# A change to a kernel

A Trainium2 kernel in raw Bass. Each change is traced through the code before it is run; then its result is given, and at the end why.

## The inputs

From the reference program:

~~~python
D_MODEL = 1024
BATCH = 1
SEQ = 2048
DEPTH = 1
D_LRU = D_MODEL // 2
D_CM = D_MODEL - D_LRU
D_MIX = D_LRU + D_CM
LRU_HEADS = 8
LRU_HEAD_DIM = D_LRU // LRU_HEADS
CM_GROUPS = 8
CONV_SHORT = 4
CONV_LONG = 31
LRU_C = 8.0
D_FF = ((8 * D_MODEL + 3 * 256 - 1) // (3 * 256)) * 256
D_IN = 2 * D_LRU + 2 * D_CM
EPS = 1e-6
kernel_name = "hymba_style_rglru_conformer_hybrid"
_drawn_inputs = setup_inputs
def setup_inputs(seed: int = 0) -> dict:
    key = jax.random.key(seed)
    ks = jax.random.split(key, 24)
    f32 = jnp.float32
    def nrm(k, shape, fan_in, scale=1.0):
        return jax.random.normal(k, shape, f32) * (scale * fan_in ** -0.5)
    def gain(k, shape):
        return 1.0 + 0.05 * jax.random.normal(k, shape, f32)
    def bias(k, shape):
        return 0.02 * jax.random.normal(k, shape, f32)
    u = jax.random.uniform(ks[9], (DEPTH, D_LRU), f32, 0.9, 0.999)
    a0 = u ** (1.0 / LRU_C)
    lru_lambda = jnp.log(a0) - jnp.log1p(-a0)
    return {
        "x": jax.random.normal(ks[0], (BATCH, SEQ, D_MODEL), f32),
        "norm_mix": gain(ks[1], (DEPTH, D_MODEL)),
        "w_in": nrm(ks[2], (DEPTH, D_MODEL, D_IN), D_MODEL),
        "conv4_w": nrm(ks[3], (DEPTH, CONV_SHORT, D_LRU), CONV_SHORT),
        "conv4_b": bias(ks[4], (DEPTH, D_LRU)),
        "gate_a_w": nrm(ks[5], (DEPTH, LRU_HEADS, LRU_HEAD_DIM, LRU_HEAD_DIM), LRU_HEAD_DIM),
        "gate_a_b": bias(ks[6], (DEPTH, D_LRU)),
        "gate_x_w": nrm(ks[7], (DEPTH, LRU_HEADS, LRU_HEAD_DIM, LRU_HEAD_DIM), LRU_HEAD_DIM),
        "gate_x_b": bias(ks[8], (DEPTH, D_LRU)),
        "lru_lambda": lru_lambda,
        "dw31_w": nrm(ks[10], (DEPTH, CONV_LONG, D_CM), CONV_LONG),
        "dw31_b": bias(ks[11], (DEPTH, D_CM)),
        "cm_ln_g": gain(ks[12], (DEPTH, D_CM)),
        "cm_ln_b": bias(ks[13], (DEPTH, D_CM)),
        "out_norm_lru": gain(ks[14], (DEPTH, D_LRU)),
        "out_norm_cm": gain(ks[15], (DEPTH, D_CM)),
        "w_out": nrm(ks[16], (DEPTH, D_MIX, D_MODEL), D_MIX, 0.5),
        "norm_ffn": gain(ks[17], (DEPTH, D_MODEL)),
        "w_gate": nrm(ks[18], (DEPTH, D_MODEL, D_FF), D_MODEL),
        "w_up": nrm(ks[19], (DEPTH, D_MODEL, D_FF), D_MODEL),
        "w_down": nrm(ks[20], (DEPTH, D_FF, D_MODEL), D_FF, 0.5),
        "norm_final": gain(ks[21], (D_MODEL,)),
    }
def setup_inputs(seed=0):
    import zlib
    import numpy as np
    out = dict(_drawn_inputs(seed))
    spreads = {}
    factors = {'gate_a_b': 8.0,
     'gate_x_b': 8.0,
     'dw31_b': 4.316,
     'cm_ln_g': 2.988,
     'cm_ln_b': 8.0,
     'out_norm_lru': 4.092,
     'out_norm_cm': 3.473,
     'norm_ffn': 3.088}
    for name, (base, spread) in spreads.items():
        noise = np.random.default_rng([zlib.crc32(name.encode()), seed]).standard_normal(out[name].shape)
        drawn = base * np.exp(spread * noise) if base else spread * noise
        out[name] = __import__('jax').numpy.asarray(drawn.astype(out[name].dtype))
    for name, factor in factors.items():
        out[name] = (out[name] * factor).astype(out[name].dtype)
    return out
~~~

## The kernel

This version passes the check below. Parts that the changes do not touch are left out, as marked.

~~~python
from contextlib import ExitStack
import concourse.bass as bass
from concourse import mybir
ALU = mybir.AluOpType
ACT = mybir.ActivationFunctionType
F32 = mybir.dt.float32
F32R = mybir.dt.float32r
BF16 = mybir.dt.bfloat16
P = 128
TILE = 512
KIB = 1024
EPS = 1e-6
LRU_C = 8.0
SCRATCH = 1024
def hybrid_block(nc, x, norm_mix, w_in, conv4_w, conv4_b, gate_a_w, gate_a_b, gate_x_w, gate_x_b,
                 lru_lambda, dw31_w, dw31_b, cm_ln_g, cm_ln_b, out_norm_lru, out_norm_cm,
                 w_out, norm_ffn, w_gate, w_up, w_down, norm_final, out):
    S, D = x.shape[1], x.shape[2]
    CH = conv4_b.shape[1]
    NJ = CH // P
    KD = D // P
    F = w_gate.shape[2]
    TAPS4, TAPS31 = conv4_w.shape[1], dw31_w.shape[1]
    HALF = 2 * TILE
    NH = S // HALF
    NS = HALF // TILE
    NT = S // P
    TPH = HALF // P
    UNITS = NH * NJ
# ... lines 30 to 33 left out
    PAD4, PAD31 = TAPS4 - 1, TAPS31 - 1
# ... lines 35 to 42 left out
    R_DW, R_DWB = 0, TAPS31
# ... lines 44 to 52 left out
    with ExitStack() as ctx:
# ... lines 54 to 56 left out
        def sem(name):
            return ctx.enter_context(nc.semaphore(name))
        h_hi = at("h_hi", [P, KD, HALF], F32R, 0)
        h_lo = at("h_lo", [P, KD, HALF], F32R, 32 * KIB)
# ... lines 61 to 68 left out
        w_hi = [at(f"w_hi{s}", [P, 2, KD, P], F32R, (64 + 16 * s) * KIB) for s in range(2)]
        w_lo = [at(f"w_lo{s}", [P, 2, KD, P], F32R, (72 + 16 * s) * KIB) for s in range(2)]
        gel = [at(f"gel{s}", [P, HALF], F32, (96 + 4 * s) * KIB) for s in range(2)]
# ... lines 72 to 79 left out
        t_hi = [at(f"t_hi{s}", [P, KD, P], F32R, (128 + 8 * s) * KIB) for s in range(2)]
        t_lo = [at(f"t_lo{s}", [P, KD, P], F32R, (132 + 8 * s) * KIB) for s in range(2)]
        uw = at("uw", [P, HALF], F32, 144 * KIB)
        su = at("su", [P, HALF], F32, 148 * KIB)
        ib = at("ib", [P, HALF], F32, 152 * KIB)
        sg = at("sg", [P, HALF], F32, 156 * KIB)
        dst = [at(f"dst{s}", [P, HALF], F32, (160 + 4 * s) * KIB) for s in range(2)]
        y_raw = [at(f"y_raw{n}", [P, KD, P], F32, o * KIB) for n, o in enumerate((90, 112, 144, 148))]
        y_hi = [at(f"y_hi{n}", [P, KD, P], F32R, o * KIB) for n, o in enumerate((104, 120, 152, 160))]
        y_lo = [at(f"y_lo{n}", [P, KD, P], F32R, o * KIB) for n, o in enumerate((96, 124, 156, 164))]
        wd_raw = at("wd_raw", [P, 2, D], F32, 144 * KIB)
        act_gate = [at(f"act_gate{n}", [P, TILE], F32, (152 + 2 * n) * KIB) for n in range(4)]
        xt = [at(f"xt{s}", [P, D], F32, (168 + 4 * s) * KIB) for s in range(3)]
        gw_raw = at("gw_raw", [P, NJ, 2, P], F32, 180 * KIB)
        xl = at("xl", [P, HALF + 32], F32, 184 * KIB)
        glu = [at(f"glu{s}", [P, HALF + 32], F32, 184 * KIB + 4224 * (1 + s)) for s in range(2)]
        x2 = at("x2", [P, TPH, D], F32, 168 * KIB)
        nd = [at(f"nd{m}", [P, NJ, TILE], F32, o * KIB) for m, o in enumerate((168, 64, 144, 64))]
        nrs = [at(f"nrs{m}", [P, TILE], F32, o * KIB) for m, o in enumerate((176, 88, 94, 88))]
        ny = [at(f"ny{m}", [P, NJ, TILE], F32, o * KIB) for m, o in enumerate((200, 72, 152, 72))]
        nsq = [at(f"nsq{m}", [P, NJ, TILE], F32, o * KIB) for m, o in enumerate((208, 80, 160, 80))]
# ... lines 101 to 119 left out
        xh = small("xh", NJ * PAD4)
        gh = small("gh", NJ * PAD31)
        hl = small("hl", NJ)
        eps = small("eps", 1)
        assert base + o <= nc.sbuf_usable_end, (base, o)
# ... lines 125 to 131 stand in the diff
        ps = [b[:, :] for b in ps]
        f32 = lambda ap: ap.bitcast(F32)
        s_par = sem("par_loaded")
        s_gw = sem("gate_weights_loaded")
        s_gmix = sem("g_row_loaded")
# ... lines 137 to 141 left out
        s_dve = sem("dve_step")
# ... lines 143 to 154 left out
        s_pair = [sem(f"pair_done{b}") for b in range(4)]
        s_free = [sem(f"pair_free{b}") for b in range(4)]
        s_tap0 = sem("tap0_done")
        s_conv4 = sem("conv4_done")
        s_chi = sem("c_hi_ready")
# ... lines 160 to 166 stand in the diff
        s_root = sem("root_ready")
        s_a = sem("a_ready")
        s_ir = sem("i_ready")
        s_ic = sem("ic_done")
        s_sic = sem("sqrt_times_ic")
# ... lines 172 to 174 left out
        s_dst = [sem(f"d_stored{s}") for s in range(2)]
        s_yst = [sem(f"y_stored{s}") for s in range(2)]
        s_nld = [sem(f"norm_loaded{m}") for m in range(S // TILE)]
        s_fold = sem("chunks_summed")
        s_mean = sem("mean_done")
        s_dc = sem("centred")
# ... lines 181 to 192 left out
        s_yswst = [sem(f"swish_stored{m}") for m in range(S // TILE)]
# ... lines 194 to 211 left out
        s_h2ld = [sem(f"h2_reloaded{st}") for st in range(NS)]
        s_x2ld = sem("x2_reloaded")
        s_fstd = sem("final_std")
        s_o = sem("out_row_ready")
# ... lines 216 to 224 stand in the diff
        CONV4_AT_LAST, SCAN_AT_LAST = 9, 11
        NORM_STEP = {2: 2, 3: 5}
        TURN_FIRST = {(1, 0, 0): 0, (1, 0, 4): 1, (1, 1, 0): 2, (1, 1, 4): 3}
        TURN_REST = {(0, 0, 1): 4, (0, 0, 5): 5, (0, 1, 1): 6, (0, 1, 5): 7}
# ... lines 229 to 231 left out
        def aux_x(g):
            return g if g < TPH else g + NS * (NJ - 1)
        def aux_g(u, st):
            return (TPH if u < NJ - 1 else NT) + NS * u + st
# ... lines 236 to 241 left out
        AUX_USES = NT + NS * UNITS
        def turned(w):
            if w < TPH:
                return t_hi[w % 2], t_lo[w % 2], slice(0, P)
            return h2_hi, h2_lo, slice((w - TPH) * P, (w - TPH + 1) * P)
        def w_out_gain(k):
            return col(k % NJ, R_ONL if k < NJ else R_ONC)
        block = ctx.enter_context(nc.Block())
        @block.sync
        def _(sp_):
# ... lines 252 to 260 left out
                load_pair_from(q, w_in_r[:, :, c0:c0 + P], w_in_r[:, :, c0 + CH:c0 + CH + P])
            def load_x(g):
                if g >= 3:
                    sp_.wait_ge(s_aux_done[1], aux_x(g - 3) + 1)
# ... lines 265 to 271 stand in the diff
                sp_.wait_ge(s_fin, u + 1)
                sp_.dma_start(y_scr[j, :, h * HALF:(h + 1) * HALF], gel[u % 2][:, :]).then_inc(s_yst[u % 2], 16)
            load_x(0)
            sp_.dma_start(g_row[:, :], norm_mix.broadcast_to([P, D])).then_inc(s_gmix, 16)
# ... lines 276 to 278 left out
            rows = [(dw31_w[0], R_DW, TAPS31), (dw31_b, R_DWB, 1), (conv4_w[0], R_C4, TAPS4), (conv4_b, R_C4B, 1),
# ... lines 280 to 284 left out
            for g, w in enumerate((gate_a_w, gate_x_w)):
# ... lines 286 to 292 left out
            def load_norm(m):
                cols = slice(m * TILE, (m + 1) * TILE)
                sp_.dma_start(nd[m][:, :, :], d_scr[:, :, cols].rearrange("j p s -> p j s")).then_inc(s_nld[m], 16)
                sp_.dma_start(ny[m][:, :, :], y_scr[:, :, cols].rearrange("j p s -> p j s")).then_inc(s_nld[m], 16)
            def store_swish(m):
                cols = slice(m * TILE, (m + 1) * TILE)
                sp_.wait_ge(s_ysw, NJ * (m + 1))
                sp_.dma_start(d_scr[:, :, cols].rearrange("j p s -> p j s"), nd[m][:, :, :]).then_inc(s_yswst[m], 16)
            def units_stored(n):
                for s in range(2):
                    sp_.wait_ge(s_dst[s], 16 * n // 2)
# ... lines 304 to 310 left out
            def load_raw(q):
                if q < PPAIRS:
                    load_pair(q)
                elif q < PPAIRS + WOQ:
                    load_w_out(q - PPAIRS)
            def load_y(w):
                if w >= 2:
                    sp_.wait_ge(s_ylo, w - 1)
                cols = slice(w * P, (w + 1) * P)
                sp_.dma_start(y_raw[yb(w)][:, 0:NJ], y_scr[:, :, cols].rearrange("j p s -> p j s")).then_inc(s_yl[w % 2], 16)
                sp_.dma_start(y_raw[yb(w)][:, NJ:KD], d_scr[:, :, cols].rearrange("j p s -> p j s")).then_inc(s_yl[w % 2], 16)
# ... lines 322 to 328 left out
            def store_h2(w):
                cols = slice(w * P, (w + 1) * P)
# ... lines 331 to 333 left out
                sp_.dma_start(hhi_scr[:, :, cols], f32(t_hi[w % 2][:, :, :])).then_inc(s_h2st[w % 2], 16)
                sp_.dma_start(hlo_scr[:, :, cols], f32(t_lo[w % 2][:, :, :])).then_inc(s_h2st[w % 2], 16)
            load_raw(2)
            load_raw(3)
            for u in range(UNITS):
# ... lines 339 to 343 left out
                elif u == UNITS - 1:
                    sp_.wait_ge(s_pair[3], PPAIRS)
# ... lines 346 to 408 left out
            for h in range(NH):
# ... lines 410 to 421 left out
                if h + 1 < NH:
                    for st in range(NS):
                        cols = slice(st * TILE, (st + 1) * TILE)
                        sp_.wait_ge(s_pair[2 * st + 1], PPAIRS + 2 * FI * (h + 1))
                        sp_.dma_start(f32(h2_hi[:, :, cols]), hhi_scr[:, :, cols]).then_inc(s_h2ld[st], 16)
                        sp_.dma_start(f32(h2_lo[:, :, cols]), hlo_scr[:, :, cols]).then_inc(s_h2ld[st], 16)
# ... lines 428 to 436 left out
        def _(pool):
# ... lines 438 to 442 left out
            g.memset(xl[:, 0:PAD4], 0.0).then_inc(s_init, 1)
            g.memset(glu[0][:, 0:PAD31], 0.0).then_inc(s_init, 1)
            g.memset(glu[1][:, 0:PAD31], 0.0).then_inc(s_init, 1)
# ... lines 446 to 452 left out
            def output(u):
                pool.wait_ge(s_h, u + 1)
                g.tensor_tensor(gel[u % 2][:, :], gel[u % 2][:, :], cv[u % 2][:, :], ALU.mult).then_inc(s_fin, 1)
            split_lo(0)
            split_lo(1)
            def gated(u):
                h, j = divmod(u, NJ)
                s = u % 2
                for st in range(NS):
                    t = glu[s][:, PAD31 + st * TILE:PAD31 + (st + 1) * TILE]
                    pool.wait_ge(s_free[2 * st], 2 * u + 1)
                    pool.wait_ge(s_free[2 * st + 1], 2 * u + 1)
                    g.tensor_tensor(t, t, sg[:, st * TILE:(st + 1) * TILE], ALU.mult).then_inc(s_glu, 1)
                halo = gh[:, j * PAD31:(j + 1) * PAD31]
                if h == 0:
                    pool.wait_ge(s_glu, (NS + 1) * u + NS)
                    g.tensor_copy(halo, glu[s][:, HALF:HALF + PAD31]).then_inc(s_glu, 1)
                else:
                    pool.wait_ge(s_conv31, u - 1)
                    g.tensor_copy(glu[s][:, 0:PAD31], halo).then_inc(s_glu, 1)
            def gated_input(u):
                pool.wait_ge(s_ir, NS * (u + 1))
                pool.wait_ge(s_clo, u + 1)
                g.tensor_tensor(cv[u % 2][:, :], cv[u % 2][:, :], ib[:, :], ALU.mult).then_inc(s_ic, 1)
            def decay(u):
                pool.wait_ge(s_te, 2 * (u + 1))
                g.tensor_scalar(uw[:, :], uw[:, :], 1.0, None, ALU.add).then_inc(s_p, 1)
                pool.wait_ge(s_p, 2 * u + 1)
                g.tensor_tensor(uw[:, :], uw[:, :], su[:, :], ALU.mult).then_inc(s_p, 1)
                pool.wait_ge(s_p, 2 * u + 2)
                g.tensor_scalar(su[:, :], uw[:, :], -2.0, None, ALU.add).then_inc(s_q, 1)
                pool.wait_ge(s_q, 2 * u + 1)
                g.tensor_tensor(su[:, :], su[:, :], uw[:, :], ALU.mult).then_inc(s_q, 1)
            def scan_input(u):
                pool.wait_ge(s_root, u + 1)
                pool.wait_ge(s_ic, u + 1)
                g.tensor_tensor(su[:, :], su[:, :], cv[u % 2][:, :], ALU.mult).then_inc(s_sic, 1)
            def fold(m, what):
                into = ny[m] if what == "lru" else nsq[m]
# ... lines 492 to 494 left out
                g.tensor_tensor(into[:, 0:2], source[:, 0:2], source[:, 2:4], ALU.add).then_inc(s_fold, 1)
                pool.wait_ge(s_fold, folded(m, what) - 1)
                g.tensor_tensor(into[:, 0], into[:, 0], into[:, 1], ALU.add).then_inc(s_fold, 1)
# ... lines 498 to 523 left out
            pool.wait_ge(s_yst[0], 16 * UNITS // 2)
# ... lines 525 to 558 left out
        def _(act):
            a = nc.scalar
            steps = [0]
            def step(ins):
                steps[0] += 1
                ins.then_inc(s_act, 1)
                act.wait_ge(s_act, steps[0])
            def split_hi(q):
                act.wait_ge(s_w[q % 2], 32 * (q // 2 + 1))
                if q >= 2:
                    act.wait_ge(s_pair[3], q - 1)
                a.copy(w_hi[q % 2][:, :, :, :], w_raw[q % 2][:, :, :, :]).then_inc(s_whi, 1)
# ... lines 571 to 574 left out
            def x_hi(g):
                i = g % TPH
                for b in range(2):
                    act.wait_ge(s_aux_done[b], aux_x(g) + 1)
                    if g == TPH and b == 0:
                        act.wait_ge(s_pair[1], PPAIRS // NH)
                    if g == TPH + TPH // 2 and b == 0:
                        act.wait_ge(s_pair[3], PPAIRS // NH)
# ... lines 583 to 589 stand in the diff
            def squares_lru(m):
                act.wait_ge(s_nld[m], 32)
                a.activation(ny[m][:, :, :], ny[m][:, :, :], ACT.Square).then_inc(s_sqy, 1)
            def squares_cm(m):
                act.wait_ge(s_dc, m + 1)
                a.activation(nsq[m][:, :, :], nd[m][:, :, :], ACT.Square).then_inc(s_sq, 1)
            def norm_std(m, bank):
                act.wait_ge(s_var, m + 1)
                a.activation(nrs[m][:, :], ps[bank], ACT.Sqrt, bias=eps[:, 0:1]).then_inc(s_nstd, 1)
            def norm_rms_lru(m, bank):
                act.wait_ge(s_rm2, m + 1)
                a.activation(rms[:, 8 * m:8 * m + 8:2], ps[bank][:, 0:4], ACT.Sqrt, bias=eps[:, 0:1]).then_inc(s_rsty, 1)
            def norm_rms_cm(m, bank):
                act.wait_ge(s_rm1, m + 1)
                a.activation(rms[:, 8 * m + 1:8 * m + 8:2], ps[bank][:, 0:4], ACT.Sqrt, bias=eps[:, 0:1]).then_inc(s_rsts, 1)
            def norm_swish(m):
                act.wait_ge(s_dn, m + 1)
                for j in range(NJ):
                    a.activation(nd[m][:, j], nd[m][:, j], ACT.Silu, scale=col(j, R_LNG), bias=col(j, R_LNB)
# ... lines 609 to 611 left out
            def evacuate(u, st, first):
                s = u % 2
                cols = slice(st * TILE, (st + 1) * TILE)
                done = 2 * u + (1 if first else 2)
                act.wait_ge(s_pair[2 * st], done)
                if first:
# ... lines 618 to 639 stand in the diff
                act.wait_ge(s_free[2], 2 * u + 2)
                if h == 0:
                    step(a.copy(halo, xl[:, HALF:HALF + PAD4]))
                else:
                    step(a.copy(xl[:, 0:PAD4], halo))
# ... lines 645 to 647 left out
                a.activation(cv[u % 2][:, :], xl[:, 0:HALF], ACT.Identity, scale=col(j, R_C4), bias=col(j, R_C4B)
                             ).then_inc(s_tap0, 1)
            def gates(u):
                j = u % NJ
                for st in range(NS):
                    cols = slice(st * TILE, (st + 1) * TILE)
                    act.wait_ge(s_aux_done[0], aux_g(u, st) + 1)
                    if st == 0 and u >= 1:
                        act.wait_ge(s_h, u)
                    a.activation(uw[:, cols], ps[6], ACT.Sigmoid, bias=col(j, R_BA)).then_inc(s_rr, 1)
                    act.wait_ge(s_aux_done[1], aux_g(u, st) + 1)
                    if st == 0 and u >= 1:
                        act.wait_ge(s_ic, u)
                    a.activation(ib[:, cols], ps[7], ACT.Sigmoid, bias=col(j, R_BX)).then_inc(s_ir, 1)
            def gate_functions(u):
                j = u % NJ
                act.wait_ge(s_rr, NS * (u + 1))
                if u == 0:
                    act.wait_ge(s_rate, 3)
                a.activation(su[:, :], uw[:, :], ACT.Tanh, scale=rate[:, j:j + 1]).then_inc(s_te, 1)
                a.activation(uw[:, :], uw[:, :], ACT.Exp, scale=rate2[:, j:j + 1]).then_inc(s_te, 1)
# ... lines 669 to 672 left out
            def c_split(u):
                act.wait_ge(s_conv4, u + 1)
                if u >= 1:
                    act.wait_ge(s_aux_done[1], aux_g(u - 1, NS - 1) + 1)
                a.copy(c_hi[:, :], cv[u % 2][:, :]).then_inc(s_chi, 1)
# ... lines 678 to 690 left out
            act.wait_ge(s_gw, 16 * 4)
            a.copy(gw_hi[:, :, :, :], gw_raw[:, :, :, :]).then_inc(s_gws, 1)
            for u in range(UNITS):
                evacuate(u, 0, True)
                evacuate(u, 1, True)
                if 2 * u + 2 < PPAIRS:
                    split_hi(2 * u + 2)
                if u >= NJ:
                    gates(u - 1)
                    gate_functions(u - 1)
                    copy_d(u - 1)
                elif u >= 1:
                    copy_d(u - 1)
                    gates(u - 1)
                    gate_functions(u - 1)
                if u == NJ - 1:
                    for g in range(TPH, TPH + 3):
                        x_std(g)
                if u == N0 + 2:
                    norm_swish(0)
# ... lines 711 to 742 left out
            def w_out_hi(n):
                q = PPAIRS + n
                act.wait_ge(s_w[q % 2], 32 * (q // 2 + 1))
                if n == 0:
                    act.wait_ge(s_pair[3], PPAIRS)
                for e in range(2):
                    ins = a.activation(wo_hi[:, 2 * n + e], w_raw[q % 2][:, e].rearrange("p k c -> p (k c)"),
                                       ACT.Copy, scale=w_out_gain(2 * n + e))
                ins.then_inc(s_whi, 1)
            def y_split(w):
# ... lines 753 to 755 left out
                a.copy(y_hi[yb(w)][:, :, :], y_raw[yb(w)][:, :, :]).then_inc(s_yhi, 1)
            w_out_hi(0)
            w_out_hi(1)
            gates(UNITS - 1)
            act.wait_ge(s_fin, UNITS - 1)
            y_split(0)
            gate_functions(UNITS - 1)
            w_out_hi(2)
            w_out_hi(3)
            squares_lru(1)
            y_split(1)
            squares_cm(1)
            root(UNITS - 1)
            y_split(2)
            norm_rms_lru(1, 7)
            norm_std(1, 6)
            copy_d(UNITS - 1)
            Q0 = PPAIRS + WOQ
            def ffn_hi(b, loaded, used):
                act.wait_ge(s_w[b], loaded)
                if used is not None:
                    act.wait_ge(s_pair[3], used)
                a.copy(wf_hi[b][:, :, :, :], w_raw[b][:, :, :, :]).then_inc(s_whi, 1)
            def down_hi(loaded, used):
# ... lines 780 to 782 left out
                a.copy(wd_hi[:, :, :], wd_raw[:, :, :]).then_inc(s_wdhi, 1)
            def h2_hi(w):
                hi, _, cols = turned(w)
                if w == 0:
                    act.wait_ge(s_wlo, PPAIRS + WOQ)
                elif 2 <= w < TPH:
                    act.wait_ge(s_h2st[w % 2], 32 * (w // 2))
                elif w == TPH:
                    act.wait_ge(s_yswst[3], 16)
                for b in range(2):
                    act.wait_ge(s_tr[b], w + 1)
                    a.copy(hi[:, 4 * b:4 * b + 4, cols],
                           ps[6 + b].rearrange("p (k s) -> p k s", k=4)).then_inc(s_h2hi, 1)
# ... lines 796 to 826 left out
            def gate_and_hidden(h, i, more):
                for b in range(2):
                    pairs = PPAIRS + 2 * FI * h + b + 1
                    for st in range(NS):
                        n = 2 * b + st
                        act.wait_ge(s_pair[2 * st], pairs + 2 * i)
                        a.activation(act_gate[n][:, :], ps[2 * st], ACT.Silu).then_inc(s_free[2 * st], 1)
                        act.wait_ge(s_free[2 * st + 1], pairs + 2 * i)
                        if n % 2 == 0:
                            act.wait_ge(s_out[3], NT + 4 * FI * h + 4 * i)
                        a.copy(f_hi[b][:, st * TILE:(st + 1) * TILE], act_gate[n][:, :]).then_inc(s_fhi, 1)
# ... lines 838 to 856 left out
        def _(dve):
            v = nc.vector
            steps = [0]
            def step(ins):
                steps[0] += 1
                ins.then_inc(s_dve, 1)
                dve.wait_ge(s_dve, steps[0])
            def x_norm(g):
# ... lines 865 to 868 left out
                v.scalar_tensor_tensor(out=xt[g % 3][:, :], in0=xt[g % 3][:, :], scalar=rstd[:, g:g + 1],
                                       in1=g_row[:, :], op0=ALU.mult, op1=ALU.mult).then_inc(s_xn, 1)
            def x_lo(g):
                i = g % TPH
                for b in range(2):
                    dve.wait_ge(s_hhi, 2 * g + b + 1)
                    cols = slice(i * P, (i + 1) * P)
                    v.tensor_tensor(h_lo[:, 4 * b:4 * b + 4, cols], ps[6 + b].rearrange("p (k s) -> p k s", k=4),
                                    f32(h_hi[:, 4 * b:4 * b + 4, cols]), ALU.subtract).then_inc(s_hlo, 1)
            def parameters():
                dve.wait_ge(s_part, 1)
                v.tensor_copy(par[:, :], ps[3][:, 0:NJ * NR]).then_inc(s_parc, 1)
# ... lines 881 to 884 left out
            def decay_rate():
# ... lines 886 to 901 left out
                v.tensor_scalar(rate[:, :], poly[:, :], LRU_C / 2, None, ALU.mult).then_inc(s_rate, 1)
                v.tensor_scalar(rate2[:, :], poly[:, :], -LRU_C, None, ALU.mult).then_inc(s_rate, 1)
# ... lines 904 to 918 left out
            def norm_centre(m, bank):
                dve.wait_ge(s_mean, m + 1)
                v.tensor_tensor(nd[m][:, :, :], nd[m][:, :, :], ps[bank][:, None, :].broadcast_to([P, NJ, TILE]),
                                ALU.subtract).then_inc(s_dc, 1)
            def norm_scale(m):
# ... lines 924 to 926 left out
                v.tensor_tensor(nd[m][:, :, :], nd[m][:, :, :], nrs[m][:, None, :].broadcast_to([P, NJ, TILE]),
                                ALU.mult).then_inc(s_dn, 1)
            def norm_rms(m):
                dve.wait_ge(s_rsty, m + 1)
                dve.wait_ge(s_rsts, m + 1)
                v.reciprocal(rms[:, 8 * m:8 * m + 8], rms[:, 8 * m:8 * m + 8]).then_inc(s_rms, 1)
            def conv4(u):
                s, j = u % 2, u % NJ
                dve.wait_ge(s_tap0, u + 1)
                for k in range(1, TAPS4):
                    ins = v.scalar_tensor_tensor(out=cv[s][:, :], in0=xl[:, k:k + HALF], scalar=col(j, R_C4 + k),
                                                 in1=cv[s][:, :], op0=ALU.mult, op1=ALU.add)
                    if k == TAPS4 - 1:
                        ins.then_inc(s_conv4, 1)
                    else:
                        step(ins)
            def scan(u):
# ... lines 944 to 949 left out
                v.tensor_tensor_scan(cv[s][:, :], uw[:, :], su[:, :], 0.0 if h == 0 else hl[:, j:j + 1],
                                     ALU.mult, ALU.add).then_inc(s_h, 1)
                if h == 0:
                    dve.wait_ge(s_h, u + 1)
                    v.tensor_copy(hl[:, j:j + 1], cv[s][:, HALF - 1:HALF]).then_inc(s_hl, 1)
            def w_out_lo(n):
                q = PPAIRS + n
                dve.wait_ge(s_whi, q + 1)
                for e in range(2):
                    k = 2 * n + e
                    ins = v.scalar_tensor_tensor(out=wo_lo[:, k], in0=w_raw[q % 2][:, e].rearrange("p k c -> p (k c)"),
                                                 scalar=w_out_gain(k), in1=f32(wo_hi[:, k]),
                                                 op0=ALU.mult, op1=ALU.subtract)
                ins.then_inc(s_wlo, 1)
            def add_row(w):
                if w == 4:
                    norm_rms(1)
                if w % 4 == 0:
                    dve.wait_ge(s_rms, w // 4 + 1)
                dve.wait_ge(s_xr[w % 4], 16 * (w // 4 + 1))
                row = x2[:, w % TPH]
                for group in range(2):
                    for dh in range(2):
                        e = 2 * group + dh
                        cols = slice(dh * TILE, (dh + 1) * TILE)
                        dve.wait_ge(s_out[e], w + 1)
                        if group:
                            dve.wait_ge(s_outf[dh], w + 1)
                        v.scalar_tensor_tensor(out=row[:, cols], in0=ps[e],
                                               scalar=rms[:, 2 * w + group:2 * w + group + 1],
                                               in1=row[:, cols], op0=ALU.mult, op1=ALU.add).then_inc(s_outf[e], 1)
# ... lines 981 to 989 stand in the diff
                                x_norm(TPH + g)
                            if place == X_LO_AT[g]:
                                x_lo(TPH + g)
                    if place == {NJ - 1: CONV4_AT_X, UNITS - 1: CONV4_AT_LAST}.get(u, CONV4_AT):
                        conv4(u)
                    if place == CENTRE_AT and u == N0:
# ... lines 996 to 1004 stand in the diff
                        w_out_lo(W_OUT_AT.index(place))
# ... lines 1006 to 1026 stand in the diff
                conv31(u)
            scan(UNITS - 1)
            def h2_lo(w):
                i = w % TPH
                hi, lo, cols = turned(w)
                for b in range(2):
                    dve.wait_ge(s_h2hi, 2 * w + b + 1)
                    v.tensor_tensor(lo[:, 4 * b:4 * b + 4, cols], ps[6 + b].rearrange("p (k s) -> p k s", k=4),
                                    f32(hi[:, 4 * b:4 * b + 4, cols]), ALU.subtract).then_inc(s_h2lo, 1)
            for w in range(NT):
                i, g = w % TPH, w
                if w:
                    add_row(w)
# ... lines 1040 to 1050 left out
                v.scalar_tensor_tensor(out=hn[w % 2][:, :], in0=x2[:, i], scalar=rstd[:, w:w + 1], in1=g_row[:, :],
                                       op0=ALU.mult, op1=ALU.mult).then_inc(s_hn, 1)
                for m, first in NORM_STEP.items():
# ... lines 1054 to 1057 left out
                    if w - first == 4:
                        norm_rms(m)
            h2_lo(NT - 1)
            def hidden(h, i):
                for b in range(2):
                    pairs = PPAIRS + 2 * FI * h + b + 1
                    for st in range(NS):
                        n = 2 * b + st
                        done = 4 * FI * h + n + 1
                        dve.wait_ge(s_free[2 * st], pairs + 2 * i)
                        dve.wait_ge(s_pair[2 * st + 1], pairs + 2 * i)
                        v.tensor_tensor(act_gate[n][:, :], act_gate[n][:, :], ps[2 * st + 1], ALU.mult
                                        ).then_inc(s_free[2 * st + 1], 1)
                        dve.wait_ge(s_fhi, done + 4 * i)
                        v.tensor_tensor(f_lo[b][:, st * TILE:(st + 1) * TILE], act_gate[n][:, :],
                                        f32(f_hi[b][:, st * TILE:(st + 1) * TILE]), ALU.subtract
                                        ).then_inc(s_flo, 1)
            def down_sum(h, i, e):
# ... lines 1076 to 1083 left out
                v.tensor_tensor(x2[:, t, dh * TILE:(dh + 1) * TILE], x2[:, t, dh * TILE:(dh + 1) * TILE],
                                ps[4 + bank], ALU.add).then_inc(s_outf[bank], 1)
            def final_row(h, t):
# ... lines 1087 to 1093 left out
                v.scalar_tensor_tensor(out=hn[n % 2][:, :], in0=x2[:, t], scalar=rstd[:, t:t + 1], in1=gfin[:, :],
                                       op0=ALU.mult, op1=ALU.mult).then_inc(s_o, 1)
# ... lines 1096 to 1106 left out
        def _(pe):
            def product(bank, lhs, rhs, chunks, start=True, stop=True, before=None):
                for n, c in enumerate(chunks):
                    if before:
                        before(c)
                    first, last = start and n == 0, stop and n == len(chunks) - 1
                    pe.matmul(bank, lhs[0](c), rhs[0](c), start=first, stop=False)
# ... lines 1114 to 1119 stand in the diff
                    if tile_ready:
                        tile_ready(st)
                    for e in range(2):
                        if used is not None:
                            pe.wait_ge(s_free[2 * st + e], used)
                        product(ps[2 * st + e],
                                (lambda k: whi[:, e, k], lambda k: wlo[:, e, k]),
                                (lambda k: hhi[:, k, cols], lambda k: hlo[:, k, cols]),
                                range(KD), before=turn and (lambda k: turn(st, e, k))).then_inc(s_pair[2 * st + e], 1)
            def turn_x(g):
                pe.wait_ge(s_xn, g + 1)
                for b in range(2):
                    free_aux(b, aux_x(g))
                    for k in range(4):
                        c = (4 * b + k) * P
                        mm = pe.transpose(ps[6 + b][:, k * P:(k + 1) * P], xt[g % 3][:, c:c + P], ident[:, :])
                    mm.then_inc(s_aux_done[b], 1)
            def free_aux(b, use):
                turned = sum(aux_x(g) < use for g in range(NT))
                gates = sum(aux_g(u, st) < use for u in range(UNITS) for st in range(NS))
                if turned:
                    pe.wait_ge(s_hlo, 2 * (turned - 1) + b + 1)
                if gates:
                    pe.wait_ge(s_rr if b == 0 else s_ir, gates)
# ... lines 1144 to 1151 left out
            def norm_rows(m, what, bank, done):
                tile, chunks = summed(m, what)
                for j in range(chunks):
                    mm = pe.matmul(ps[bank], mean_w[:, :], tile[:, j], start=j == 0, stop=j == chunks - 1)
                mm.then_inc(done, 1)
            def norm_columns(m, what, bank, done):
                tile, chunks = summed(m, what)
                for t in range(TILE // P):
                    for j in range(chunks):
                        mm = pe.matmul(ps[bank][:, t:t + 1], tile[:, j, t * P:(t + 1) * P], mean_w[:, 0:1],
# ... lines 1162 to 1174 left out
            for j in range(NJ):
                mm = pe.transpose(ps[3][:, j * NR:(j + 1) * NR], par_rows[0:NR, j * P:(j + 1) * P], ident[0:NR, 0:NR])
# ... lines 1177 to 1179 left out
            def project(q):
                h, r = divmod(q, 2 * NJ)
                pe.wait_ge(s_wlo, q + 1)
                def tiles(st):
                    pe.wait_ge(s_hlo, 2 * (h * TPH + (st + 1) * TILE // P))
                    if q == 0 and st == 1:
                        pe.wait_ge(s_parc, 1)
                def turn(st, e, k):
                    if q % 2 == 1 and q > 1 and (st, e, k) == GATES_REST:
                        gates_tile(q // 2 - 1, 1)
                    if q in (2 * N0 + 2, 2 * N0 + 4) and (st, e, k) == NORM_BETWEEN:
                        pe.wait_ge(s_rr, NS * (q // 2 - 1))
                        pe.wait_ge(s_ir, NS * (q // 2 - 1))
                        if q == 2 * N0 + 2:
                            norm_mean(0, 6)
                        else:
                            norm_var(0, 7)
                            norm_sums_lru(0, 6)
                    if r == 0 and (st, e, k) in TURN_REST:
# ... lines 1199 to 1205 stand in the diff
                    pe.wait_ge(s_gws, 2)
                if u == N0:
                    pe.wait_ge(s_dc, 1)
                if u == N0 + 1:
                    pe.wait_ge(s_rsty, 1)
# ... lines 1211 to 1213 left out
            def gates_tile(u, st):
                j = u % NJ
                cols = slice(st * TILE, (st + 1) * TILE)
                for e in range(2):
                    free_aux(e, aux_g(u, st))
                    product(ps[6 + e], (lambda c: gw_hi[:, j, e], lambda c: gw_lo[:, j, e]),
                            (lambda c: c_hi[:, cols], lambda c: c_lo[:, cols]), range(1)
                            ).then_inc(s_aux_done[e], 1)
            for u in range(UNITS):
# ... lines 1223 to 1227 left out
            pe.wait_ge(s_rr, NS * (UNITS - 1))
            norm_sums_cm(0, 6)
            gates_ready(UNITS - 1)
            for st in range(NS):
                gates_tile(UNITS - 1, st)
            def turn_h2(w):
                pe.wait_ge(s_hn, w + 1)
                for b in range(2):
# ... lines 1236 to 1239 left out
                    for k in range(4):
                        c = (4 * b + k) * P
                        mm = pe.transpose(ps[6 + b][:, k * P:(k + 1) * P], hn[w % 2][:, c:c + P], ident[:, :])
                    mm.then_inc(s_tr[b], 1)
            free_aux(0, AUX_USES)
            norm_mean(1, 6)
            for b in range(4):
                pe.wait_ge(s_free[b], PPAIRS)
            def norm_steps(w):
                if w == NORM_STEP[2] + 1:
                    pe.wait_ge(s_dcopy, UNITS)
                    norm_sums_cm(1, 5)
                for m, first in NORM_STEP.items():
                    if w - first == 1:
                        pe.wait_ge(*((s_dcopy, UNITS) if m == 2 else (s_dc, 3)))
                        norm_mean(m, 4)
                    if w - first == 2:
                        pe.wait_ge(s_rsts, m)
                        norm_var(m, 5)
                    if w - first == 3:
                        pe.wait_ge(s_nstd, m + 1)
                        norm_sums_lru(m, 5)
# ... lines 1262 to 1264 left out
            for w in range(NT):
                b = yb(w)
                pe.wait_ge(s_ylo, w + 1)
                for group in range(2):
                    if group:
# ... lines 1270 to 1275 stand in the diff
                        if w:
                            pe.wait_ge(s_outf[e], w)
                        product(ps[e],
                                (lambda k: y_hi[b][:, k], lambda k: y_lo[b][:, k]),
                                (lambda k: wo_hi[:, k, cols], lambda k: wo_lo[:, k, cols]),
                                range(group * NJ, (group + 1) * NJ)).then_inc(s_out[e], 1)
                if w == 0:
                    free_aux(1, AUX_USES)
                    norm_sums_lru(1, 7)
                    pe.wait_ge(s_dc, 2)
# ... lines 1286 to 1292 left out
            def last_tiles(st):
                pe.wait_ge(s_h2lo, 2 * (TPH + (st + 1) * TILE // P))
                for e in range(2):
                    pe.wait_ge(s_outf[2 * st + e], NT)
            def iteration(h, i, first=False):
                for b in range(2):
                    pe.wait_ge(s_wlo, Q0 + 2 * FI * h + b + 1 + 2 * i)
                    if first and b == 0:
                        pair(wf_hi[b], wf_lo[b], h2_hi, h2_lo, PPAIRS, last_tiles, last_rows)
                    else:
                        pair(wf_hi[b], wf_lo[b], h2_hi, h2_lo, PPAIRS + 2 * FI * h + b + 2 * i)
                pe.wait_ge(s_wdlo, FI * h + 1 + i)
                for t0 in range(0, TPH, 2):
                    for c in range(2):
# ... lines 1307 to 1310 left out
                        for e in range(4):
                            t, dh = t0 + e // 2, e % 2
                            rows, cols = slice(t * P, (t + 1) * P), slice(dh * TILE, (dh + 1) * TILE)
                            if c == 0:
                                pe.wait_ge(s_outf[e], NT + 4 * FI * h + t0 // 2 + 4 * i)
                            mm = product(ps[4 + e], (lambda n: f_hi[n][:, rows], lambda n: f_lo[n][:, rows]),
                                         (lambda n: wd_hi[:, n, cols], lambda n: wd_lo[:, n, cols]),
# ... lines 1318 to 1347 left out
~~~

## The check

Each version is built for the chip and then run in the instruction-level simulator with its race detector on. The run must end, and the outputs must be finite and agree with the reference within bounds. A version can fail by a data race, a semaphore race, a deadlock, NaN or inf, wrong values, a read of memory that it has not written, or a refusal by the build. The simulator fills memory that was never written with NaN and refuses most reads of bytes that still belong to an earlier tile. The race detector takes semaphore waits and drains, with what follows from them, as order. Queue order serves between TensorE's matmuls and transposes, except in the row-tile case below; on another engine it does not order a compute instruction's write after an earlier compute instruction's read, whatever the distance. It also counts as data races, when nothing orders them, two engines on one PSUM bank and 32-partition quadrant, reads included; two matmuls from different row tiles of one tiling mode into one bank and quadrant; and two Pool instructions in which different Q7 cores both read or both write the same 16 partitions, the cores being counted from each operand's start partition. A wait on an engine's compute instruction covers its earlier compute instructions. Most reads of SBUF or PSUM bytes last written under another tensor's name are refused, padding included.

## Change 1, to the kernel above

~~~diff
--- before.py
+++ after.py
@@ -125,7 +125,9 @@
         par_rows = hn[0]
         def col(j, r):
             return par[:, j * NR + r:j * NR + r + 1]
-        ps = [ctx.enter_context(nc.psum_tensor(f"ps{b}", [P, TILE], F32)) for b in range(4)]
+        ps = [ctx.enter_context(nc.psum_tensor(f"ps{b}", [P, TILE], F32)) for b in range(2)]
+        acc2 = ctx.enter_context(nc.psum_tensor("acc2", [P, HALF], F32))
+        ps += [acc2[:, 0:TILE], acc2[:, TILE:HALF]]
         acc = ctx.enter_context(nc.psum_tensor("acc", [P, HALF], F32))
         ps += [acc[:, 0:TILE], acc[:, TILE:HALF]]
         ps += [ctx.enter_context(nc.psum_tensor(f"ps{b}", [P, TILE], F32)) for b in (6, 7)]
@@ -160,7 +162,9 @@
         s_clo = sem("c_lo_ready")
         s_glu = sem("glu_done")
         s_conv31 = sem("conv31_done")
-        s_dcopy = sem("d_copied")
+        s_even = sem("even_taps_done")
+        s_dcopy = sem("even_taps_copied")
+        s_dadd = sem("d_complete")
         s_te = sem("tanh_and_exp_ready")
         s_p = sem("one_minus_a_ready")
         s_q = sem("a2_minus_one_ready")
@@ -216,9 +220,13 @@
         s_ost = [sem(f"out_stored{n}") for n in range(2)]
         HALVES = (1, 0)
         N0 = NJ + 1
+        even, odd = list(range(0, TAPS31, 2)), list(range(1, TAPS31, 2))
+        TAP_ORDER = even[:2]
+        for n in range(len(odd)):
+            TAP_ORDER += [odd[n]] + even[2 + n:3 + n]
         CONV4_AT, CENTRE_AT, LATE_AT = 19, 16, 27
         W_OUT_AT = (12, 14, 17, 19)
-        CENTRE_AT_LAST, ROW0_AT = 16, 24
+        CENTRE_AT_LAST = 16
         CONV4_AT_X = 18
         X_NORM_AT = (7, 8, 9, 10, 12, 13, 14, 15)
         X_LO_AT = (9, 10, 11, 12, 14, 15, 16, 17)
@@ -265,7 +273,7 @@
                 sp_.dma_start(xt[g % 3][:, :], xr[g]).then_inc(s_x[g % 3], 16)
             def store_d(u):
                 h, j = divmod(u, NJ)
-                sp_.wait_ge(s_dcopy, u + 1)
+                sp_.wait_ge(s_dadd, u + 1)
                 sp_.dma_start(d_scr[j, :, h * HALF:(h + 1) * HALF], dst[u % 2][:, :]).then_inc(s_dst[u % 2], 16)
             def store_y(u):
                 h, j = divmod(u, NJ)
@@ -583,7 +591,7 @@
                     a.copy(h_hi[:, 4 * b:4 * b + 4, i * P:(i + 1) * P],
                            ps[6 + b].rearrange("p (k s) -> p k s", k=4)).then_inc(s_hhi, 1)
             def copy_d(u):
-                act.wait_ge(s_conv31, u + 1)
+                act.wait_ge(s_even, u + 1)
                 if u >= 2:
                     act.wait_ge(s_dst[u % 2], 16 * (u // 2))
                 a.copy(dst[u % 2][:, :], acc[:, :]).then_inc(s_dcopy, 1)
@@ -618,22 +626,22 @@
                     if st == 0 and u >= 2:
                         act.wait_ge(s_conv31, u - 1)
                         act.wait_ge(s_glu, (NS + 1) * (u - 1))
-                    a.copy(glu[s][:, PAD31 + st * TILE:PAD31 + (st + 1) * TILE], ps[2 * st]).then_inc(s_free[2 * st], 1)
+                    a.copy(glu[s][:, PAD31 + st * TILE:PAD31 + (st + 1) * TILE], ps[0]).then_inc(s_free[2 * st], 1)
                 else:
                     if st == 0 and u >= 1:
                         act.wait_ge(s_conv4, u)
-                    a.copy(xl[:, PAD4 + st * TILE:PAD4 + (st + 1) * TILE], ps[2 * st]).then_inc(s_free[2 * st], 1)
+                    a.copy(xl[:, PAD4 + st * TILE:PAD4 + (st + 1) * TILE], ps[0]).then_inc(s_free[2 * st], 1)
                     if st == NS - 1:
                         tap0(u)
                 act.wait_ge(s_pair[2 * st + 1], done)
                 if first:
                     if u >= 1:
                         act.wait_ge(s_glu, (NS + 1) * (u - 1) + st + 1)
-                    a.activation(sg[:, cols], ps[2 * st + 1], ACT.Sigmoid).then_inc(s_free[2 * st + 1], 1)
+                    a.activation(sg[:, cols], ps[1], ACT.Sigmoid).then_inc(s_free[2 * st + 1], 1)
                 else:
                     if st == 0 and u >= 2:
                         act.wait_ge(s_yst[s], 16 * (u // 2))
-                    a.activation(gel[s][:, cols], ps[2 * st + 1], ACT.Gelu_apprx_tanh).then_inc(s_free[2 * st + 1], 1)
+                    a.activation(gel[s][:, cols], ps[1], ACT.Gelu_apprx_tanh).then_inc(s_free[2 * st + 1], 1)
             def tap0(u):
                 h, j = divmod(u, NJ)
                 halo = xh[:, j * PAD4:(j + 1) * PAD4]
@@ -981,9 +989,8 @@
             def conv31(u):
                 j = u % NJ
                 t = glu[u % 2]
-                last = 0
-                for k in range(TAPS31):
-                    place = k
+                last = [0, 0]
+                for place, k in enumerate(TAP_ORDER):
                     if u == NJ - 1:
                         for g in range(TPH):
                             if place == X_NORM_AT[g]:
@@ -996,9 +1003,6 @@
                         norm_centre(0, 6)
                     if u == UNITS - 1 and place == SCAN_AT_LAST:
                         scan(u - 1)
-                    if u == UNITS - 1 and place == ROW0_AT:
-                        norm_rms(0)
-                        add_row(0)
                     if u == UNITS - 1 and place == CENTRE_AT_LAST:
                         norm_centre(1, 6)
                     if u == UNITS - 1 and place in W_OUT_AT:
@@ -1006,21 +1010,35 @@
                     if place == LATE_AT:
                         if u == N0 + 1:
                             norm_scale(0)
+                    e = k % 2
+                    sum_ = (acc, acc2)[e]
                     if k == 0:
                         dve.wait_ge(s_glu, (NS + 1) * (u + 1))
                         if u >= 1:
                             dve.wait_ge(s_dcopy, u)
-                        ins = v.tensor_scalar(acc[:, :], t[:, 0:HALF], col(j, R_DW), col(j, R_DWB), ALU.mult, ALU.add)
+                        ins = v.tensor_scalar(sum_[:, :], t[:, 0:HALF], col(j, R_DW), col(j, R_DWB), ALU.mult, ALU.add)
+                    elif k == 1:
+                        if u >= 1:
+                            dve.wait_ge(s_dadd, u)
+                        ins = v.tensor_scalar(sum_[:, :], t[:, 1:1 + HALF], col(j, R_DW + 1), None, ALU.mult)
                     else:
-                        dve.wait_ge(s_dve, last)
-                        ins = v.scalar_tensor_tensor(out=acc[:, :], in0=t[:, k:k + HALF], scalar=col(j, R_DW + k),
-                                                     in1=acc[:, :], op0=ALU.mult, op1=ALU.add)
+                        dve.wait_ge(s_dve, last[e])
+                        ins = v.scalar_tensor_tensor(out=sum_[:, :], in0=t[:, k:k + HALF], scalar=col(j, R_DW + k),
+                                                     in1=sum_[:, :], op0=ALU.mult, op1=ALU.add)
                     if k == TAPS31 - 1:
+                        ins.then_inc(s_even, 1)
+                    elif place == TAPS31 - 1:
                         ins.then_inc(s_conv31, 1)
                     else:
                         steps[0] += 1
-                        last = steps[0]
+                        last[e] = steps[0]
                         ins.then_inc(s_dve, 1)
+                dve.wait_ge(s_conv31, u + 1)
+                dve.wait_ge(s_dcopy, u + 1)
+                v.tensor_tensor(dst[u % 2][:, :], dst[u % 2][:, :], acc2[:, :], ALU.add).then_inc(s_dadd, 1)
+                if u == UNITS - 1:
+                    norm_rms(0)
+                    add_row(0)
                 if u >= 1 and u < UNITS - 1:
                     scan(u - 1)
             for u in range(UNITS):
@@ -1114,6 +1132,20 @@
                     pe.matmul(bank, lhs[0](c), rhs[1](c), start=False, stop=False)
                     mm = pe.matmul(bank, lhs[1](c), rhs[0](c), start=False, stop=last)
                 return mm
+            def mixer_pair(q, tile_ready, turn):
+                whi, wlo = w_hi[q % 2], w_lo[q % 2]
+                for st in range(NS):
+                    cols = slice(st * TILE, (st + 1) * TILE)
+                    if tile_ready:
+                        tile_ready(st)
+                    for e in range(2):
+                        if st == 1:
+                            pe.wait_ge(s_free[e], q + 1)
+                        elif q:
+                            pe.wait_ge(s_free[2 + e], q)
+                        product(ps[e], (lambda k: whi[:, e, k], lambda k: wlo[:, e, k]),
+                                (lambda k: h_hi[:, k, cols], lambda k: h_lo[:, k, cols]),
+                                range(KD), before=lambda k: turn(st, e, k)).then_inc(s_pair[2 * st + e], 1)
             def pair(whi, wlo, hhi, hlo, used, tile_ready=None, turn=None):
                 for st in range(NS):
                     cols = slice(st * TILE, (st + 1) * TILE)
@@ -1199,7 +1231,7 @@
                         turn_x(h * TPH + TURN_REST[st, e, k])
                     if r == 2 * NJ - 1 and h + 1 < NH and (st, e, k) in TURN_FIRST:
                         turn_x((h + 1) * TPH + TURN_FIRST[st, e, k])
-                pair(w_hi[q % 2], w_lo[q % 2], h_hi, h_lo, q if q else None, tiles if r == 0 else None, turn)
+                mixer_pair(q, tiles if r == 0 else None, turn)
             def gates_ready(u):
                 pe.wait_ge(s_clo, u + 1)
                 if u == 0:
@@ -1270,6 +1302,8 @@
                         norm_steps(w)
                     if w == 0:
                         pe.wait_ge(s_wlo, PPAIRS + WOQ // 2 * (group + 1))
+                        if group:
+                            pe.wait_ge(s_dadd, UNITS)
                     for dh in range(2):
                         e = 2 * group + dh
                         cols = slice(dh * TILE, (dh + 1) * TILE)
~~~

### Trace

1. Hunks in order.
 - PSUM list: `ps0`, `ps1`, then `acc2` [P, 1024] F32 as `ps[2]`, `ps[3]`; `acc` stays as `ps[4]`, `ps[5]`, and banks 6 and 7 stay.
 - Semaphores: `s_even` and `s_dadd` are new; `s_dcopy` is now named `even_taps_copied`.
 - Constants: `TAP_ORDER` is new; `ROW0_AT` is removed.
 - `store_d` waits on `s_dadd`.
 - `copy_d` waits on `s_even` and still copies `acc` to `dst`.
 - `evacuate` reads `ps[0]` and `ps[1]` for both values of `st`.
 - `conv31`: even taps go into `acc`, odd taps into `acc2`, and a closing add goes into `dst`; `norm_rms(0)` and `add_row(0)` move to the end of the last unit.
 - `mixer_pair` replaces `pair` in `project`, using banks 0 and 1 only.
 - Output rows: `s_dadd >= UNITS` is required before group 1 of w=0.

2. Sizes. `CH` is 512, so NJ=4; S is 2048 and HALF 1024, so NH=2, NS=2, UNITS=8, PPAIRS presumably 16. Banks: 1+1+2+2+1+1 = 8, exactly 16 KiB per partition. Each matmul output stays 512 fp32 in one bank.

3. Tap order. `even` is 0..30 (16 taps), `odd` is 1..29 (15 taps). The list is 0, 2, 1, 4, 3, 6, ..., 27, 30, 29, which is 31 entries. Place 29 is k=30 (`s_even`) and place 30 is k=29 (`s_conv31`). Tap 2 waits on `last[0]` from tap 0; tap 3 waits on `last[1]` from tap 1; tap 29 waits on tap 27. Each running sum therefore has a wait between write and read, and every tap appears once. The bias enters once, through k=0.

4. Could `s_conv31` now release `glu` too early? It is on the last tap issued, and a wait on that instruction covers the earlier even taps, so both sets of reads are over.

5. Does the parameter transpose in `ps[3]` clash with `acc2`? The DVE copy reads `ps[3]` and raises `s_parc`. The first `acc2` write is in `conv31(0)`, after `s_glu >= 3`. That needs `s_free[2] >= 1`, which needs `s_pair[2] >= 1`, which PE issues after `pe.wait_ge(s_parc, 1)` in `tiles(1)`. The write after read is ordered.

6. Banks 0 and 1. For q=0: st=0 has no wait; st=1 waits `s_free[e] >= 1`, raised by `evacuate(0, 0, True)`. For q=1: st=0 waits `s_free[2+e] >= 1` (tile 1 of pair 0); st=1 waits `s_free[e] >= 2`. For q=15: 15, then 16. Each overwrite follows its own evacuation. `GATES_REST` and the ACT lines around `evacuate(u, 0, False)` are left out, so whether a gates tile sits behind the new st=1 wait cannot be read here.

7. `acc` and `acc2` reuse. k=0 of unit u waits `s_dcopy >= u`, so ACT has read `acc`. k=1 waits `s_dadd >= u`, so the DVE add has read `acc2`. For `dst`, ACT writes after `s_dst`, DVE adds after `s_dcopy >= u+1`, and the DMA reads after `s_dadd >= u+1`. These bytes are ordered. The add has one PSUM input (`acc2`) and one SBUF input, which is legal for VectorE.

8. The new blocking wait needs its neighbours on DVE. The end of `conv31(u)` is now:
 `dve.wait_ge(s_conv31, u + 1)`, `dve.wait_ge(s_dcopy, u + 1)`, the add, then for 1 <= u < 7 `scan(u - 1)`.
 So `scan(u - 1)` now runs only after `copy_d(u)`. Before the change, `s_dcopy >= u+1` was first required at k=0 of the next unit, after `scan(u - 1)`. Question: does ACT reach `copy_d(u)` without needing that scan?

9. First trips. ACT iteration 1 runs `copy_d(0)` before `gates(0)`. `copy_d(0)` needs `s_even >= 1`, and nothing needs a scan. DVE passes the end of `conv31(0)`; there is no scan at u=0. ACT iteration 2: `copy_d(1)` precedes `gates(1)`, and `gates(1)` waits `s_h >= 1`. DVE at the end of `conv31(1)` gets `s_dcopy = 2`, then runs `scan(0)`, so `s_h = 1`. Iteration 3 is alike: `copy_d(2)`, then `gates(2)` with `s_h >= 2` from `scan(1)`. On these trips the branch `elif u >= 1` copies first, and the order holds.

10. ACT iteration 4 takes the other branch, `if u >= NJ:` with `gates(u - 1)`, `gate_functions(u - 1)`, `copy_d(u - 1)`. `gates(3)` contains, at st=0, `act.wait_ge(s_h, u)` with u=3, so `s_h >= 3`. `s_h` is raised once per `scan`; the third is `scan(2)`. `scan(2)` stands at the end of `conv31(3)`, since 3 < UNITS-1. Ahead of it DVE sits on `dve.wait_ge(s_dcopy, 4)`. The fourth `s_dcopy` comes only from `copy_d(3)`, which ACT issues after `gates(3)`.
 The cycle: ACT waits `s_h >= 3` (value 2); DVE waits `s_dcopy >= 4` (value 3). Neither queue can pass its wait.

11. Can another increment break it? The printed `s_h` increment is on `tensor_tensor_scan` only; the `hl` copy raises `s_hl`. The early call `scan(u - 1)` at `SCAN_AT_LAST` is guarded by `u == UNITS - 1`. The ACT branch order is unchanged by the diff. The wait inside `gates` stands under `st == 0 and u >= 1`, true for u=3. No timing avoids the cycle.

12. Remaining places. At u=7 a second loop appears. PE at w=0, group 1 waits `s_dadd >= 8`; that add waits `s_dcopy >= 8`; ACT issues `copy_d(7)` after `norm_rms_lru(1, 7)`, which waits `s_rm2 >= 2`. PE issues `norm_sums_lru(1, 7)` only after group 1 of w=0. The body of `norm_sums_lru` is left out, though its name matches that wait. This lies beyond the first stall.
 Banks 4 and 5 are reused by the norm steps after `s_dcopy >= UNITS`, and banks 2 and 3 by group 1 after `s_dadd >= UNITS`; both are ordered.

13. Weighing. The PSUM sharing and the split sums close by their waits. The wait of step 8 closes a cycle with the ACT order for units from NJ on, certain on every schedule, first met at the end of `conv31(3)`. The second loop of step 12 comes later. The forecast is a hang with ACT on `s_h >= 3` and DVE on `s_dcopy >= 4`.

Verdict before the run: it deadlocks (chance of passing: 2 in 100).

### Result

The version deadlocked.

~~~text
DeadlockException: Deadlock detected!
simulate(): machine quiescent with 14 timeline(s) still parked — deadlock:
  Core 0: DVE waits for ACT, ACT waits for DVE.
  The program has branches, so an instruction said to be still to come may never run.
  Core 0: DVE is stuck at I-2504 (TensorTensor, kernel.py:1038): even_taps_copied (Sem140) is 3 and must be >= 4. ACT I-1318 (TensorCopy, kernel.py:597) would add 1, but comes 9 instructions after I-1305, where ACT is stuck; 4 more instructions would add to it.
  Core 0: ACT is stuck at I-1305 (Activation, kernel.py:665): scan_done (Sem150) is 2 and must be >= 3. DVE I-2507 (TensorScalarPtr, kernel.py:958) would add 1, but comes 2 instructions after I-2504, where DVE is stuck; 5 more instructions would add to it.
  Core 0: SP is stuck at I-245 (DMACopy, kernel.py:281): unit_final (Sem152) is 2 and must be >= 3. PL I-714 (TensorTenso
~~~

## Trying a fix

Steps 10 and 12. DVE I-2504 needs even_taps_copied 4 and has 3; ACT I-1305 needs scan_done 3 and has 2. A repair can put `scan(u - 1)` before the closing wait, and `copy_d(UNITS - 1)` before `norm_rms_lru(1, 7)`. The message is cut at PL.

~~~diff
--- before.py
+++ after.py
@@ -775,8 +775,8 @@
             squares_cm(1)
             root(UNITS - 1)
+            copy_d(UNITS - 1)
             y_split(2)
             norm_rms_lru(1, 7)
             norm_std(1, 6)
-            copy_d(UNITS - 1)
             Q0 = PPAIRS + WOQ
             def ffn_hi(b, loaded, used):
@@ -1034,4 +1034,6 @@
                         last[e] = steps[0]
                         ins.then_inc(s_dve, 1)
+                if u >= 1 and u < UNITS - 1:
+                    scan(u - 1)
                 dve.wait_ge(s_conv31, u + 1)
                 dve.wait_ge(s_dcopy, u + 1)
@@ -1040,6 +1042,4 @@
                     norm_rms(0)
                     add_row(0)
-                if u >= 1 and u < UNITS - 1:
-                    scan(u - 1)
             for u in range(UNITS):
                 conv31(u)
~~~

The scan no longer stands behind the copy that ACT issues after `gates`. The last copy no longer waits for a matmul group that PE issues after `s_dadd`. All counts stay. The main risk is a hidden cycle: `NORM_BETWEEN` is left out, and if it lies at st=1 the new bank wait of `mixer_pair` stands before `norm_mean(0, 6)`, while `norm_centre` precedes `conv4`. A pass is somewhat likelier than not. Chance of passing: 66 in 100.

The patched version passed the check.

The pass confirms that the two moves together end the hang; no chip ran the patched version. The patch cures the fault and keeps the split sums and the two-bank pairs. In units 1 to 6 the closing add now stands behind `scan(u - 1)`, and `y_split(2)` stands behind the last copy. Moving `copy_d(UNITS - 1)` rests on the left-out body of `norm_sums_lru`, and no run tested it alone.

## Why change 1 failed

Two in-order queues that each wait for an instruction behind the other's wait cannot proceed; this follows from the code. The original kernel had the same ACT order, but DVE needed `s_dcopy` only at k = 0 of the next unit, after `scan(u - 1)`. A chip would hang too (not run): the Trainium skill's PSUM page makes the ScalarE and VectorE queues strict FIFO, and no timing changes these waits.

The trace in hindsight. The forecast was right. Steps 8 and 10 decided it, and step 11's claim that no timing avoids the cycle agrees with the quiescent machine. Step 6 left the place of `GATES_REST` open; the patched version keeps `mixer_pair` and passes, so its bank waits close no cycle there. Step 12's second loop rests on the left-out body of `norm_sums_lru`. The failing run stopped before it, and the patched version moves the last copy ahead of it, so no run shows whether it would have closed.

To carry over. When an engine gains a blocking wait on another engine's result in front of an existing instruction, list what that instruction and those behind it release. Then check, in every branch of the other engine's order, that the awaited result is issued before anything needing one of these releases, directly or through a third engine's queue.
